# A change to a kernel

A Trainium2 kernel in raw Bass. Each change is traced through the code before it is run; then its result is given, and at the end why.

## The inputs

From the reference program:

~~~python
D_MODEL = 1024
BATCH = 1
SEQ = 256
DEPTH = 1
DEC_BATCH = 8
DEC_SEQ = 1
PAST_LEN = 2048
PAGE_SIZE = 128
D_CONV = D_MODEL
CONV_W = 3
N_RET_HEADS = 4
RET_DK = D_MODEL // N_RET_HEADS
RET_DV = 2 * RET_DK
RET_QK = N_RET_HEADS * RET_DK
RET_VDIM = N_RET_HEADS * RET_DV
RET_CHUNK = 128
ROPE_BASE = 10000.0
N_EXPERTS = 32
TOP_K = 4
D_FF = D_MODEL
SWIGLU_ALPHA = 1.702
SWIGLU_LIMIT = 7.0
EXPERT_BLOCK = 128
NORM_EPS = 1e-5
SPLIT_WIDTHS = (D_CONV, D_CONV, D_CONV, RET_QK, RET_QK, RET_VDIM, RET_VDIM, D_MODEL, D_MODEL)
N_IN_COLS = sum(SPLIT_WIDTHS)
kernel_name = "hybrid_conv_retention_moe_step"
_drawn_inputs = setup_inputs
def setup_inputs(seed: int = 0) -> dict:
    key = jax.random.key(seed)
    ks = jax.random.split(key, 20)
    f32 = jnp.float32
    nrm = lambda k, s, sc: jax.random.normal(k, s, f32) * sc
    return {
        "x_prompt": nrm(ks[0], (BATCH, SEQ, D_MODEL), 1.0),
        "x_sample": nrm(ks[1], (DEC_BATCH, DEC_SEQ, D_MODEL), 1.0),
        "state_conv": nrm(ks[2], (DEPTH, DEC_BATCH, CONV_W - 1, D_CONV), 0.5),
        "state_ret": nrm(ks[3], (DEPTH, DEC_BATCH, N_RET_HEADS, RET_DK, RET_DV), 0.1),
        "norm1": 1.0 + nrm(ks[4], (DEPTH, D_MODEL), 0.02),
        "w_in": nrm(ks[5], (DEPTH, D_MODEL, N_IN_COLS), D_MODEL ** -0.5),
        "conv_w": nrm(ks[6], (DEPTH, CONV_W, D_CONV), CONV_W ** -0.5),
        "w_a": nrm(ks[7], (DEPTH, D_CONV, D_MODEL), D_CONV ** -0.5),
        "w_b": nrm(ks[8], (DEPTH, RET_VDIM, D_MODEL), RET_VDIM ** -0.5),
        "w_o": nrm(ks[9], (DEPTH, D_MODEL, D_MODEL), D_MODEL ** -0.5),
        "norm2": 1.0 + nrm(ks[10], (DEPTH, D_MODEL), 0.02),
        "w_router": nrm(ks[11], (DEPTH, D_MODEL, N_EXPERTS), D_MODEL ** -0.5),
        "b_router": nrm(ks[12], (DEPTH, N_EXPERTS), 0.01),
        "w_e1": nrm(ks[13], (DEPTH, N_EXPERTS, D_MODEL, 2 * D_FF), D_MODEL ** -0.5),
        "b_e1": nrm(ks[14], (DEPTH, N_EXPERTS, 2 * D_FF), 0.02),
        "w_e2": nrm(ks[15], (DEPTH, N_EXPERTS, D_FF, D_MODEL), D_FF ** -0.5),
        "b_e2": nrm(ks[16], (DEPTH, N_EXPERTS, D_MODEL), 0.02),
        "norm_f": 1.0 + nrm(ks[17], (D_MODEL,), 0.02),
    }
def setup_inputs(seed=0):
    import zlib
    import numpy as np
    out = dict(_drawn_inputs(seed))
    spreads = {}
    factors = {'b_router': 2.813, 'b_e1': 5.501, 'b_e2': 6.277, 'norm_f': 2.87}
    for name, (base, spread) in spreads.items():
        noise = np.random.default_rng([zlib.crc32(name.encode()), seed]).standard_normal(out[name].shape)
        drawn = base * np.exp(spread * noise) if base else spread * noise
        out[name] = __import__('jax').numpy.asarray(drawn.astype(out[name].dtype))
    for name, factor in factors.items():
        out[name] = (out[name] * factor).astype(out[name].dtype)
    return out
~~~

## The kernel

This version passes the check below. Parts that the changes do not touch are left out, as marked.

~~~python
import concourse.bass as bass
from concourse import mybir
from contextlib import ExitStack
import numpy as np
F32 = mybir.dt.float32
BF16 = mybir.dt.bfloat16
I32 = mybir.dt.int32
ALU = mybir.AluOpType
ACT = mybir.ActivationFunctionType
AX = mybir.AxisListType
D = 1024
LP = 256
NS = 8
T = LP + NS
TT = 3
ROWS = (128, 128, NS)
KD = D // 128
H = 4
DK = D // H
DV = 2 * DK
NV = DV // 128
PAST = 2048
E = 32
TOP = 4
SLOTS = 64
PAIRS = E // 2
MAX_ROUNDS = -(-T // SLOTS)
ALPHA = 1.702
LIMIT = 7.0
EPS = 1e-5
PRIMED = 1
ADDS = 5
ADD_BANKS = (3, 6, 7, 4, 2)
TURN_BANKS = (5, 3)
Y_BANKS = (4, 2)
ADD_TILES = ((0, 0), (0, 1), (1, 0), (1, 1))
TILE_ORDER = (2, 0, 1)
EARLY = 128 + NS
TURNED_AT = (0, EARLY, 128)
# ... lines 40 to 45 stand in the diff
W1_CHUNKS = 4
W2_CHUNKS = W1_CHUNKS // 2
W1_KS, W2_FS = KD // W1_CHUNKS, KD // W2_CHUNKS
PAIR_CHUNKS = 2 * (W1_CHUNKS + W2_CHUNKS)
WIDE = W1_KS * 2 * D
SLOT_CHUNKS = WIDE // CH
RING_SLOTS = RING // SLOT_CHUNKS
WIDE_SLOTS = RING_SLOTS + 2
FIRST_ORDER = (0, 1, 2, 3, 6, 4, 5, 7, 8, 9, 10, 11)
COUNTED = PAIR_CHUNKS - 4
QUARTERS = 4
QUARTER_BANKS = (2, 0, 1, 2)
EPS_SUM, LAST_SUM, REST_SUM = 3, 4, 5
SQUARES = 6
SPARE_PAIRS = 2
SPARE_PARTS = 5
C_ID = 0
C_TRI = C_ID + 128
C_KDEC = C_TRI + 128
C_SLOT = C_KDEC + 2 * H
C_THR = C_SLOT + SLOTS
C_PICK = C_THR + MAX_ROUNDS
C_COS = C_PICK + E + 2
# ... lines 69 to 76 left out
def shape_constants():
# ... lines 78 to 80 left out
    inv = f(10000.0) ** (-np.linspace(0.0, 1.0, 128, dtype=f))
    ang = (pos[None, :] * inv[:, None]).astype(f)
# ... lines 83 to 95 left out
    c[:, C_SLOT:C_SLOT + SLOTS] = RANKED + np.arange(SLOTS)
    c[:, C_THR:C_THR + MAX_ROUNDS] = np.arange(MAX_ROUNDS) * SLOTS
    for part in range(4):
        c[32 * part:32 * part + E, C_PICK:C_PICK + E + 2] = np.eye(E)[:, np.arange(E + 2) % E]
    return c
def mixer_parts():
    def columns(name, row, c, last):
        return [(name, row + 512 * half, c, last) for half in range(2)]
# ... lines 104 to 119 left out
        for half in range(2):
# ... lines 121 to 131 left out
def round_of_fillings():
    count, nth = [0] * WIDE_SLOTS, {}
# ... lines 134 to 170 left out
DEFERRED = (2, 3)
# ... lines 172 to 175 left out
def mixer_order():
# ... lines 177 to 231 left out
    at = {e: i for i, e in enumerate(order)}
# ... lines 233 to 237 left out
def bank_plan(order):
    count, plan = [0] * 8, {}
    def use(name, bank):
        count[bank] += 1
        plan[name] = (bank, count[bank])
    use("x_sums", SUM_BANK)
    n = 0
    for event in order:
        what, *which = event
        if what in ("proj", "v"):
            use(event, n % PROJ_BANKS)
            n += 1
        elif what == "step" and which[0] % NS == SUMMED - 1:
            use(("rs", which[0] // NS), RS_BANK)
        elif what in ("rsT", "kt"):
            use(event, TURN_BANK)
        elif what in ("sc", "ss"):
            use(event, SUM_BANK)
        elif what in ("out", "st"):
            use((what, which[0], 0), 6)
            use((what, which[0], 1), 7)
        elif what == "ct":
            use(event, 6)
    use(("wo", 2, 0), 4)
    for t in range(2):
        for c in range(2):
            use(("wo", t, c), 2 * t + c)
    use(("hT", 2, 0), 0)
    for n, (t, g) in enumerate([(0, 0), (0, 1), (1, 0), (1, 1)]):
# ... lines 267 to 278 stand in the diff
    plan, uses = bank_plan(order)
    ctx = ExitStack()
    with ctx:
        def sb(name, shape, dt=F32):
            return ctx.enter_context(nc.sbuf_tensor(name, shape, dt))
        def sem(name):
            return ctx.enter_context(nc.semaphore(name))
        ring = sb("ring", [128, RING, CH])
        hx = sb("hx", [128, TT, D])
        cst = sb("cst", [128, N_CONST])
        sums3 = sb("sums3", [128, 2, QUARTERS + 2])
        par = sb("par", [128, KD, N_PAR])
        ones = sb("ones", [128, 128])
        stat = sb("stat", [128, 16])
        router = sb("router", [128, KD, E])
        router_b = sb("router_b", [128, E])
        rg = sb("rg", [128, 2, TT, E + 2])
        rgc = sb("rgc", [128, 2, TT, 2])
        rounds_i = sb("rounds_i", [128, 1], I32)
        hs = sb("hs", [128, D // 4])
        arena = sb("arena", [128, 21700])
        def view(at, *dims):
# ... lines 301 to 324 left out
        st = view(14000, 2, DV)
# ... lines 326 to 342 left out
        xn2 = [view(0, D), cst[:, C_COS:C_COS + D], view(1024, D)]
        hT = view(8704, KD, T)
        ws = view(0, D)
        route = view(14400, 20, E)
        squares2 = [view(10816, D), view(10816 + 3 * D // 2, D), view(18144, D)]
        xp = view(10816, 3 * 2 * D // 2).bitcast(BF16).rearrange("p (t n d) -> p t n d", n=3, t=2)
# ... lines 349 to 353 left out
        xps = view(13888, D // 2).bitcast(BF16)
        P = view(2048, TT * 2 * SLOTS // 2).bitcast(BF16).rearrange("p (t s) -> p t s", s=SLOTS)
# ... lines 356 to 369 left out
        P32 = view(10560, 2, SLOTS)
# ... lines 371 to 379 left out
        tri_b = sb("tri_b", [128, 128], BF16)
        ones_b = sb("ones_b", [128, 128], BF16)
        sel_b = sb("sel_b", [128, TT, E], BF16)
# ... lines 383 to 385 left out
        psum = [ctx.enter_context(nc.psum_tensor(f"bank{n}", [128, 512], F32)) for n in range(8)]
# ... lines 387 to 390 left out
        slot_no = cst[:, C_SLOT:C_SLOT + SLOTS]
# ... lines 392 to 407 left out
        x_in = [sem(f"x_in{t}") for t in range(TT)]
# ... lines 409 to 434 left out
        h_decode, xps_ready = sem("h_decode"), sem("xps_ready")
        xn2_ready, below_max, gate_exp = sem("xn2_ready"), sem("below_max"), sem("gate_exp")
        selected, routed, rounds_ready = sem("selected"), sem("routed"), sem("rounds_ready")
        first_hot = sem("first_hot")
        cols_ready, pick_ready, pick_read, P_ready = sem("cols_ready"), sem("pick_ready"), sem("pick_read"), sem("P_ready")
        gathered, xg_lo, xg_hi = sem("gathered"), sem("xg_lo"), sem("xg_hi")
# ... lines 441 to 452 left out
        def fill(pe, name):
            bank, n = plan[name]
            if n > 1:
                pe.wait_ge(emptied[bank], n - 1)
            return psum[bank]
        def fills(ins, name):
            ins.then_inc(filled[plan[name][0]], 1)
        def read(eng, name):
            bank, n = plan[name]
            eng.wait_ge(filled[bank], n)
            return psum[bank]
        def empties(ins, name):
            ins.then_inc(emptied[plan[name][0]], 1)
        def was_read(eng, name):
            bank, n = plan[name]
            eng.wait_ge(emptied[bank], n)
# ... lines 469 to 488 left out
        def _(sp):
# ... lines 490 to 496 left out
            def load_raw(half):
                sp.dma_start(x_raw[:, 4 * half:4 * half + 4, :], a["x_turned"][:, 4 * half:4 * half + 4, :]).then_inc(raw_in[half], 16)
# ... lines 499 to 501 left out
            sp.dma_start(par[:, :, :], a["rows"]).then_inc(par_in, 16)
# ... lines 503 to 518 left out
            def used(it, n):
                if n < 2 * W1_CHUNKS:
                    e, part = divmod(n, W1_CHUNKS)
                    if part == W1_CHUNKS - 1:
                        sp.wait_ge(up_done, 2 * it + (e + 1))
                    else:
                        sp.wait_ge(chunk_used, COUNTED * it + ((W1_CHUNKS - 1) * e + part + 1))
                else:
                    e, part = divmod(n - 2 * W1_CHUNKS, W2_CHUNKS)
                    if part == W2_CHUNKS - 1:
                        sp.wait_ge(down_done, 2 * it + (e + 1))
                    else:
                        sp.wait_ge(chunk_used, COUNTED * it + (2 * (W1_CHUNKS - 1) + (W2_CHUNKS - 1) * e + part + 1))
            def load_spare(pair, parts):
                src = w_pairs[pair, PAIR_CHUNKS // 2 - 1][:, WIDE:2 * WIDE]
                for part in parts:
                    if part < len(spare):
                        dst, c = spare[part], slice(D * part, D * (part + 1))
                    else:
                        at = D * len(spare) + 512 * (part - len(spare))
                        dst, c = (spare_low, spare_high)[part - len(spare)], slice(at, at + 512)
                    sp.dma_start(dst, src[:, c]).then_inc(spare_in, 16)
            def load_pair(it, pair, number, fresh=False):
# ... lines 542 to 560 left out
                for n in FIRST_ORDER if number == 0 else range(PAIR_CHUNKS):
# ... lines 562 to 571 left out
                    dst = slots[at]
# ... lines 573 to 578 left out
                    elif not is_wide(number):
                        if number == 0 and fresh and n == WIDE_SLOTS:
                            was_filled(sp, ("st", DEFERRED[0], 1))
                            sp.wait_ge(xn2_ready, 4)
# ... lines 583 to 587 left out
                        sp.dma_start(dst, mine).then_inc(slot_in[at], 16)
                        if number == 0 and fresh and n == 4:
                            was_filled(sp, ("hT", 2, 0))
                            sp.wait_ge(xn2_ready, 1)
# ... lines 592 to 596 left out
            def load_tail(it):
                used(it, PAIR_CHUNKS - 1)
                sp.dma_start(tail, a["tail"]).then_inc(tail_in, 16)
                sp.dma_start(nfb, a["norm_f"].rearrange("(o n) -> o n", o=1).to_broadcast([128, D])).then_inc(tail_in, 16)
# ... lines 601 to 633 left out
        def _(pool):
            pool.memset(stat[:, :], 1.0).then_inc(const_set, 1)
            pool.memset(ones[:, :], 1.0).then_inc(const_set, 1)
            pool.memset(rg[:, :, :, :], 0.0).then_inc(const_set, 1)
# ... lines 638 to 641 left out
            pool.memset(ones_b[:, :], 1.0).then_inc(const_set, 1)
            pool.memset(hs[:, :], 0.0).then_inc(hs_zero, 1)
            src = a["state_ret"][0]
            total = H * NS
# ... lines 646 to 651 left out
            def load_v(n):
# ... lines 653 to 657 left out
                pool.dma_start(vb[n % 2], v_dram[h, b:b + 1, :].to_broadcast([128, DV])).then_inc(vb_in[n % 2], 16)
            was_filled(pool, order[1])
            pool.dma_start(router[:, :, :], a["w_router"][0].rearrange("(k p) e -> p k e", p=128)).then_inc(router_in, 16)
            pool.dma_start(router_b[:, :], a["b_router"].to_broadcast([128, E])).then_inc(router_in, 16)
# ... lines 662 to 675 left out
            for n in range(3):
                pool.wait_ge(S_out[n], 16 * len(range(n, total, 3)))
# ... lines 678 to 684 left out
            pool.dma_start(b1[0:E, :], a["b_e1"][0]).then_inc(late_in, 16)
            pool.dma_start(b2[0:E, :], a["b_e2"][0]).then_inc(late_in, 16)
            pool.dma_start(n2b[:, :], a["norm2"][0:1, :].to_broadcast([128, D])).then_inc(late_in, 16)
# ... lines 688 to 693 left out
            pool.tensor_copy(pick[:, :, :], cst[:, C_PICK:C_PICK + 2].rearrange("p (e o) -> p e o", o=1)
                             .to_broadcast([128, 2, SLOTS])).then_inc(pick_ready, 1)
            pool.memset(xps[:, :], 0.0).then_inc(parts_zero, 1)
            def rest(i):
                part, t, lo, hi = SPLITS[i]
# ... lines 699 to 701 left out
                if part == 0:
                    src, dst = xn2[t][0:n, lo:hi], xn2[t][0:n, lo:hi]
                else:
                    src, dst = xn2[t][0:n, lo:hi], xp[:, t, 2, lo:hi] if t < 2 else sample_part[0:n, 2, :]
                    pool.wait_ge(rest_ready, SPLITS.index((0, t, lo, hi)) + 1)
                pool.tensor_tensor(dst, src, is_part, ALU.subtract).then_inc(rest_ready, 1)
            for i in range(4):
                rest(i)
            pool.wait_ge(gathered, 2 + PRIMED)
# ... lines 711 to 715 left out
            with pool.Fori(0, rounds) as r:
                with pool.Fori(0, PAIRS) as pair:
                    it = r * PAIRS + pair
                    e = 2 * pair + 2
                    pool.wait_ge(P_ready, 2 * it + (2 + PRIMED))
                    pool.tensor_copy(rgc[:, :, :, :], rg[:, :, :, bass.ds(e, 2)]).then_inc(cols_ready, 1)
                    pool.wait_ge(pick_read, it + (1 + PRIMED))
                    pool.tensor_copy(pick[:, :, :],
                                     cst[:, bass.ds(e + C_PICK, 2)].rearrange("p (e o) -> p e o", o=1)
                                     .to_broadcast([128, 2, SLOTS])).then_inc(pick_ready, 1)
# ... lines 726 to 737 left out
        def _(ac):
            for primed in (xg_lo,):
                ac.sem_inc(primed, PRIMED)
# ... lines 741 to 743 left out
            for half in range(2):
                ac.wait_ge(raw_in[half], 16)
# ... lines 746 to 749 left out
            for event in order:
# ... lines 751 to 795 left out
                elif what == "out":
                    for g in range(2):
                        use = ("out", h, g)
# ... lines 799 to 808 left out
                elif what == "st":
                    for g in range(2):
                        use = ("st", h, g)
# ... lines 812 to 817 left out
                    ac.dma_start(o["ret_prompt"][0, 0, h].rearrange("(k p) v -> p k v", p=128), st[:, :, :]).then_inc(st_out, 16)
# ... lines 819 to 841 left out
                elif what == "proj":
# ... lines 843 to 853 left out
                    elif name in ("ga", "gb"):
# ... lines 855 to 859 left out
                        dst = (gas if name == "ga" else gbs)[:, 4 * g + j, :]
# ... lines 861 to 866 left out
            def split(part, t, lo=0, hi=D):
                n = ROWS[t]
                if part == 0:
                    ac.wait_ge(xn2_ready, TILE_ORDER.index(t) + 1 + (1 if lo else 0))
                else:
                    ac.wait_ge(rest_ready, SPLITS.index((0, t, lo, hi)) + 1)
                dst = xp[:, t, part, lo:hi] if t < 2 else sample_part[0:n, part, :]
                ac.activation(dst, xn2[t][0:n, lo:hi], ACT.Copy).then_inc(part_ready, 1)
            use = ("wo", 2, 0)
# ... lines 876 to 896 left out
            for part in range(3):
                ac.activation(xps[32 * part:32 * part + NS, :], sample_part[0:NS, part, :], ACT.Copy).then_inc(xps_ready, 1)
            for c in range(2):
                was_read(ac, ("wo", 1, c))
            ac.wait_ge(xps_ready, 3)
# ... lines 902 to 904 left out
            def low_half(g):
                ac.wait_ge(gathered, 2 * g + (1 + PRIMED))
                ac.activation(xgT[:, 0:4, :], psum[6][:, :].rearrange("p (k s) -> p k s", k=4), ACT.Copy).then_inc(xg_lo, 1)
            def state_half(i, g):
                ac.activation(st_kept[i][:, g, :], read(ac, ("st", DEFERRED[i], g))[:, :], ACT.Copy).then_inc(kept_read, 1)
            ac.wait_ge(xn2_ready, 4)
# ... lines 911 to 914 left out
            ac.activation(route[:, 3:6, :], route[:, 3:6, :], ACT.Exp).then_inc(gate_exp, 1)
# ... lines 916 to 923 left out
            def square(t, q):
                dst = unused_squares[2 * q + t] if q < 2 else squares3[:, 2 * (q - 2) + t, :]
# ... lines 926 to 928 left out
            with ac.Fori(0, rounds) as r:
                def expert_pair(pair, last=False):
                    it = r * PAIRS + pair
                    ac.wait_ge(pg_turned, it + (1 + PRIMED))
                    ac.wait_ge(pad_zero, 1)
                    ac.activation(pgT[:, 0:T], psum[TURN_BANKS[0]][:, 0:T], ACT.Copy).then_inc(pgT_ready, 1)
                    for e in range(2):
# ... lines 936 to 942 left out
                        ac.activation(actT[:, e, :], psum[TURN_BANKS[e]][:, :], ACT.Copy).then_inc(actT_ready, 1)
# ... lines 944 to 973 left out
            ac.activation(stat[:, 7:8], psum[3][:, 0:1], ACT.Sqrt, scale=1.0 / D, bias=stat[:, 15:16]).then_inc(hs_root, 1)
# ... lines 975 to 984 left out
        def _(v):
            steps = [0]
            for primed in (P_ready, xg_hi):
                v.sem_inc(primed, PRIMED)
            v.sem_inc(added, ADDS)
            def own(ins):
                steps[0] += 1
                ins.then_inc(dve, 1)
            def settle():
                v.wait_ge(dve, steps[0])
# ... lines 995 to 1013 left out
            def mean_to(src, dst, out_sem):
                v.tensor_scalar(dst, src, 1.0 / D, EPS, ALU.mult, ALU.add).then_inc(out_sem, 1)
# ... lines 1016 to 1028 left out
            v.tensor_tensor(x_squares[:, 0, :], x_squares[:, 0, :], x_squares[:, 1, :], ALU.add).then_inc(x_summed, 1)
# ... lines 1030 to 1042 left out
            def rotate(event):
                _, (name, g), j = event
                dst, cs, sn = (qT, cos, sin) if name == "q" else (kT, cosk, sink)
# ... lines 1046 to 1056 left out
                v.tensor_tensor(dst[:, j - 1, :], rot[:, 0, :], rot[:, 1, :], ALU.subtract).then_inc(qk_ready, 1)
                v.tensor_tensor(dst[:, j, :], rot[:, 2, :], rot[:, 3, :], ALU.add).then_inc(qk_ready, 1)
# ... lines 1059 to 1061 left out
            for event in order:
                what, *which = event
                if what == "prep":
# ... lines 1065 to 1070 left out
                    v.scalar_tensor_tensor(S[n % 3][:, 1, :], vb[n % 2], ks[:, h % 2, NS + b:NS + b + 1],
                                           S[n % 3][:, 1, :], ALU.mult, ALU.add).then_inc(S_new, 1)
                elif what == "dot":
# ... lines 1074 to 1076 left out
                    v.scalar_tensor_tensor(rq[:, n % SUMMED, :], S[n % 3][:, 1, :], qv[:, h % 2, NS + b:NS + b + 1],
                                           rq[:, n % SUMMED, :], ALU.mult, ALU.add).then_inc(rq_ready, 1)
# ... lines 1079 to 1088 left out
                elif what == "sqr":
                    h = which[0]
                    v.wait_ge(sq_ready, h + 1)
                    v.tensor_tensor(sq[:, 0:2, :], sq[:, 0:2, :], sq[:, 2:4, :], ALU.add).then_inc(sq_half, 1)
                    v.wait_ge(sq_half, h + 1)
                    v.tensor_tensor(sq[:, 0, :], sq[:, 0, :], sq[:, 1, :], ALU.add).then_inc(sq_sum, 1)
# ... lines 1095 to 1115 left out
                elif what == "sc":
                    h = which[0]
                    bank = read(v, event)
# ... lines 1119 to 1121 left out
                    empties(v.tensor_tensor(sc[:, LP:384], bank[:, LP:384], mask(h, 128), ALU.mult), event)
                elif what == "taps":
# ... lines 1124 to 1127 left out
                    for j in range(4):
                        was_read(v, ("proj", ("ch", g), j))
                    settle()
# ... lines 1131 to 1134 left out
                    settle()
                    for j in range(4):
                        own(v.scalar_tensor_tensor(cv[:, j, 0:LP], U[:, j, 1:LP + 1], tap(j, 1), cv[:, j, 0:LP], ALU.mult, ALU.add))
                        own(v.scalar_tensor_tensor(cv[:, j, LP:T], old[:, j, 1, :], tap(j, 1), cv[:, j, LP:T], ALU.mult, ALU.add))
                    settle()
                    for j in range(4):
                        own(v.scalar_tensor_tensor(cv[:, j, :], U[:, j, 2:T + 2], tap(j, 2), cv[:, j, :], ALU.mult, ALU.add))
                    settle()
                elif what == "proj":
                    (name, g), j = which
                    if name in ("q", "k"):
# ... lines 1146 to 1152 left out
                        if (name, g, j) == ("q", 0, 3):
                            v.wait_ge(cst_in[0], 16)
                            own(v.tensor_copy(tri_b[:, :], tri))
                    elif name == "g":
                        v.wait_ge(gate_sig, 4 * g + j + 1)
                        bank = psum[plan[event][0]]
                        empties(v.tensor_tensor(sg[:, g % 2, j, :], sg[:, g % 2, j, :], bank[:, 0:T], ALU.mult), event)
                        if j == 3:
                            for i in range(4):
                                was_read(v, ("proj", (name, g), i))
                    elif name == "ch":
                        bank = read(v, event)
                        was_read(v, ("proj", ("cc", g), j))
# ... lines 1166 to 1169 left out
                            was_filled(v, ("ct", 0))
                        empties(v.tensor_tensor(U[:, j, 2:T + 2], bank[:, 0:T], cc[:, j, :], ALU.mult), event)
                    elif name == "cb":
                        bank = read(v, event)
                        empties(v.tensor_tensor(aT[:, 4 * g + j, :], bank[:, 0:T], cv[:, j, :], ALU.mult), event)
                    elif name == "wa":
                        bank = read(v, event)
                        was_read(v, ("proj", ("ga", g), j))
                        empties(v.tensor_tensor(merged[:, 4 * g + j, :], gas[:, 4 * g + j, :], bank[:, 0:T], ALU.mult), event)
                        if (g, j) == (1, 3):
                            prepare_experts()
                    elif name == "wb":
                        bank = read(v, event)
                        was_read(v, ("proj", ("gb", g), j))
                        empties(v.tensor_tensor(gbs[:, 4 * g + j, :], gbs[:, 4 * g + j, :], bank[:, 0:T], ALU.mult), event)
                        was_read(v, event)
                        was_read(v, ("proj", ("wa", g), j))
                        v.tensor_tensor(merged[:, 4 * g + j, :], merged[:, 4 * g + j, :], gbs[:, 4 * g + j, :], ALU.add)\
                            .then_inc(merged_ready, 1)
            def turned(t, g):
                n = ROWS[t]
                use = ("hT", t, g)
# ... lines 1192 to 1200 stand in the diff
            def logits(t):
                n = ROWS[t]
# ... lines 1203 to 1220 stand in the diff
                                       ALU.mult, ALU.mult).then_inc(xn2_ready, 1)
            for t in TILE_ORDER:
                n = ROWS[t]
                v.wait_ge(x_in[t], 16)
                if t < 2:
                    for c in range(2 if t == 0 else 1):
                        bank = read(v, ("wo", t, c))
                        empties(v.tensor_tensor(hx[0:n, t, 512 * c:512 * (c + 1)], hx[0:n, t, 512 * c:512 * (c + 1)],
                                                bank[0:n, :], ALU.add), ("wo", t, c))
                        if (t, c) == (1, 0):
                            turned(2, 0)
                            turned(0, 0)
                            turned(1, 0)
                            empties(v.tensor_copy(early, read(v, "early_logits")[:, 0:EARLY]), "early_logits")
                else:
                    was_read(v, ("wo", 2, 0))
                    v.tensor_tensor(hx[0:n, t, :], hx[0:n, t, :], ws[0:n, :], ALU.add).then_inc(h_decode, 1)
                    v.wait_ge(h_decode, 1)
                    v.wait_ge(late_in, 48)
                    own(v.memset(route[:, :, :], 0.0))
                if t == 1:
                    read(v, "logits")
                    own(logits(2))
                    empties(logits(0), "logits")
                    was_read(v, "logits")
                    settle()
                    for u in (2, 0):
                        own(v.max(top8[:, u, :], L[:, u, :]))
                    settle()
                    choose((2, 0), slice(0, 3, 2))
# ... lines 1251 to 1256 stand in the diff
                v.wait_ge(root2, TILE_ORDER.index(t) + 1)
                own(v.reciprocal(stat[:, 9 + t:10 + t], stat[:, 6 + t:7 + t]))
                settle()
                if t != 1:
                    scaled(t, 0, D)
            scaled(1, 0, D // 2)
            read(v, "last_logits")
            empties(logits(1), "last_logits")
            was_read(v, "last_logits")
            own(v.max(top8[:, 1, :], L[:, 1, :]))
            settle()
# ... lines 1268 to 1282 stand in the diff
            was_read(v, "rank")
# ... lines 1284 to 1291 stand in the diff
            own(v.tensor_scalar(below, cst[:, C_THR:C_THR + MAX_ROUNDS], fullest, None, ALU.is_lt))
            settle()
            own(v.reduce_sum(n_rounds, below, AX.X))
            v.tensor_tensor(ex, L, wide(top8[:, :, 0:1]), ALU.subtract).then_inc(below_max, 1)
            settle()
            v.tensor_copy(rounds_i[:, :], n_rounds).then_inc(rounds_ready, 1)
            def high_half(g):
                v.wait_ge(gathered, 2 * g + (2 + PRIMED))
                v.tensor_copy(xgT[:, 4:8, :], psum[7][:, :].rearrange("p (k s) -> p k s", k=4)).then_inc(xg_hi, 1)
            high_half(0)
            v.wait_ge(gate_exp, 1)
            own(v.tensor_tensor(ex, ex, sel_b[:, :, :], ALU.mult))
            settle()
            own(v.reduce_sum(total, ex, AX.X))
            settle()
            own(v.reciprocal(inv, total))
            settle()
            own(v.tensor_tensor(rg[:, 1, 0:2, 0:E], ex[:, 0:2, :], inv[:, 0:2, :].to_broadcast([128, 2, E]), ALU.mult))
            own(v.tensor_scalar(rg[0:NS, 1, 2, 0:E], ex[0:NS, 2, :], inv[0:NS, 2, :], None, ALU.mult))
            settle()
            own(v.tensor_scalar(rg[:, 0, :, E:E + 2], rg[:, 0, :, 0:2], float(SLOTS), None, ALU.subtract))
            own(v.tensor_copy(rg[:, 1, :, E:E + 2], rg[:, 1, :, 0:2]))
            v.wait_ge(P_ready, 1 + PRIMED)
            settle()
            v.sem_inc(routed, 1)
            for t in range(TT):
                ins = v.tensor_tensor(Pg[:, 2 * t:2 * t + 2, :], P[:, 2 * t:2 * t + 2, :], first_pair(1, t), ALU.mult)
                if t < 2:
                    own(ins)
            ins.then_inc(P_ready, 1)
            v.wait_ge(rounds_ready, 1)
            rounds = v.value_load(rounds_i[0:1, 0:1], min_val=1, max_val=MAX_ROUNDS)
            slots = slot_no.rearrange("p (o s) -> p o s", o=1).to_broadcast([128, 2 * TT, SLOTS])
            def per_slot(n):
                return rgc[:, n, :, :].rearrange("p t (e o) -> p (t e) o", o=1).to_broadcast([128, 2 * TT, SLOTS])
            def one_hots(g, it):
                v.wait_ge(cols_ready, g)
                v.wait_ge(gathered, 2 * g + PRIMED)
                v.tensor_tensor(P, slots, per_slot(0), ALU.is_equal).then_inc(P_ready, 1)
                v.wait_ge(P_ready, 2 * g + (1 + PRIMED))
                v.wait_ge(pg_turned, it + PRIMED)
                v.tensor_tensor(Pg, P, per_slot(1), ALU.mult).then_inc(P_ready, 1)
            def add_results(n):
                v.wait_ge(combined, ADDS * n + 1)
                v.tensor_tensor(hs[:, :], hs[:, :], psum[ADD_BANKS[0]][:, 0:256], ALU.add).then_inc(added, 1)
                for i, (t, c) in enumerate(ADD_TILES):
                    v.wait_ge(combined, ADDS * n + (i + 2))
                    v.tensor_tensor(hx[:, t, 512 * c:512 * (c + 1)], hx[:, t, 512 * c:512 * (c + 1)],
                                    psum[ADD_BANKS[i + 1]][:, :], ALU.add).then_inc(added, 1)
                v.wait_ge(added, ADDS * n + 2 * ADDS)
            def activate(it, e):
                v.wait_ge(up_done, 2 * it + (e + 1))
                v.tensor_scalar(gcl, psum[2 * e][:, :], LIMIT, None, ALU.min).then_inc(g_clip, 1)
                if e == 1:
                    v.wait_ge(act_turned, 2 * it + 1)
                v.tensor_scalar(ucl, psum[2 * e + 1][:, :], LIMIT, -LIMIT, ALU.min, ALU.max).then_inc(u_clip, 1)
                v.wait_ge(g_clip, 2 * it + e + 1)
                v.wait_ge(u_clip, 2 * it + e + 1)
                v.scalar_tensor_tensor(ucl, ucl, 1.0, gcl, ALU.add, ALU.mult).then_inc(ug_ready, 1)
# ... lines 1351 to 1353 left out
            def expert_pair(r, pair, first=False, last=False):
# ... lines 1355 to 1363 left out
                for e in range(1 if last else 2):
                    v.wait_ge(down_done, 2 * it + e + 1)
                    v.tensor_copy(ysb[SLOTS * e:SLOTS * (e + 1), 0:512], psum[Y_BANKS[e]][0:64, :]).then_inc(y_ready, 1)
            def add_quarter(r, it, q):
                for t in range(2):
# ... lines 1369 to 1372 left out
                    v.tensor_tensor(by_quarter[:, t, :, q, :], by_quarter[:, t, :, q, :],
                                    bank_of_quarter(t, q).rearrange("p (c n) -> p c n", c=2),
                                    ALU.add).then_inc(quarter_added if q < 2 else added, 1)
            def last_columns(r, it):
# ... lines 1377 to 1383 left out
                v.tensor_tensor(hs[:, :], hs[:, :], psum[ADD_BANKS[0]][:, 0:256], ALU.add).then_inc(added, 1)
                v.wait_ge(quarter_squared, SQUARES * r + 2 * SQUARES)
                v.reduce_sum(sums3[:, :, REST_SUM:REST_SUM + 1], sums3[:, :, 0:EPS_SUM + 1], AX.X).then_inc(mean3, 1)
# ... lines 1387 to 1407 left out
        def _(pe):
            at = [0]
            for primed in (pg_turned, gathered, pick_read):
                pe.sem_inc(primed, PRIMED)
# ... lines 1412 to 1450 left out
            for event in order:
# ... lines 1452 to 1521 left out
                elif what == "step":
                    n = which[0]
                    h, last_b = divmod(n, NS)
                    use = ("rs", h)
# ... lines 1526 to 1559 left out
            def out_product(t, c, ks=range(KD)):
                bank = fill(pe, ("wo", t, c)) if ks[0] == 0 else psum[plan["wo", t, c][0]]
# ... lines 1562 to 1564 left out
                if ks[-1] == KD - 1:
                    fills(ins, ("wo", t, c))
            def turn(t, g):
                rows = ROWS[t]
                if t == 2:
                    pe.wait_ge(h_decode, 1)
                else:
                    was_read(pe, ("wo", t, g))
                bank = fill(pe, ("hT", t, g))
                for i in range(4 if t < 2 else KD):
                    k = 4 * g + i
                    ins = pe.transpose(bank[:, rows * i:rows * (i + 1)], hx[0:rows, t, 128 * k:128 * (k + 1)],
                                       ident[0:rows, 0:rows])
                fills(ins, ("hT", t, g))
            def route_logits(t, ks=range(KD)):
                if t == 1 and ks[0] == 0:
                    fill(pe, "last_logits")
                rows = ROWS[t]
                for g in range(2 if t < 2 else 1):
                    if 4 * g in ks:
                        was_read(pe, ("hT", t, g))
                for k in ks:
                    ins = pe.matmul(psum[plan[bank_of_logits(t)][0]][0:rows, E * t:E * (t + 1)], hT[:, k, TURNED_AT[t]:TURNED_AT[t] + rows],
                                    router[:, k, :], start=k == 0, stop=k == KD - 1)
                return ins
            def early_logits():
                for t, g in ((2, 0), (0, 0), (0, 1)):
                    was_read(pe, ("hT", t, g))
                bank = fill(pe, "early_logits")
# ... lines 1594 to 1596 left out
                fills(ins, "early_logits")
            def logits_of_rows():
                was_read(pe, "early_logits")
                bank = fill(pe, "logits")
                for t in (0, 2):
                    ins = pe.matmul(bank[0:ROWS[t], E * t:E * (t + 1)], early[:, TURNED_AT[t]:TURNED_AT[t] + ROWS[t]],
                                    cst[:, C_PICK:C_PICK + E], start=True, stop=True)
                fills(ins, "logits")
            def final_states(first, last):
                pe.wait_ge(kept_in, 32 * len(DEFERRED))
                for step in range(first, last):
                    i, g, t = step // 4, step // 2 % 2, step % 2
                    use = ("st", DEFERRED[i], g)
                    bank = fill(pe, use) if t == 0 else psum[plan[use][0]]
                    ins = pe.matmul(bank[:, :], k_kept[i][:, t, 128 * g:128 * (g + 1)], v_kept[i][:, t, :],
                                    start=t == 0, stop=t == 1)
                    if t == 1:
                        fills(ins, use)
            bank = fill(pe, ("wo", 2, 0))
            for k in range(KD):
                pe.wait_ge(merged_ready, k + 1)
                for j in range(4):
                    w = weight(n + 2 * (j // 2) + k // 4, k % 4)[:, 256 * (j % 2):256 * (j % 2 + 1)]
                    ins = pe.matmul(bank[32 * j:32 * j + NS, 0:256], merged[:, k, LP:T], w, start=k == 0, stop=k == KD - 1)
            fills(ins, ("wo", 2, 0))
            out_product(0, 0)
            out_product(0, 1)
            out_product(1, 0)
            for t, g in ((2, 0), (0, 0), (0, 1), (1, 0)):
                turn(t, g)
            out_product(1, 1, range(0, 4))
            pe.wait_ge(router_ready, 1)
            early_logits()
            route_logits(1, range(0, 4))
# ... lines 1631 to 1673 stand in the diff
            pe.wait_ge(kept_read, 2)
            pe.wait_ge(emptied[1], uses[1])
            def gather(g):
                pe.wait_ge(P_ready, 2 * g + (1 + PRIMED))
                pe.wait_ge(xg_lo, g + PRIMED)
                pe.wait_ge(xg_hi, g + PRIMED)
                for half in range(2):
                    for k in range(4 * half, 4 * half + 4):
                        out = psum[6 + half][:, 128 * (k % 4):128 * (k % 4 + 1)]
                        for t in range(2):
                            for part in range(3):
                                pe.matmul(out, xp[:, t, part, 128 * k:128 * (k + 1)], P[:, 2 * t:2 * t + 2, :],
                                          start=t == 0 and part == 0, stop=False)
                        ins = pe.matmul(out, xps[:, 128 * k:128 * (k + 1)], P[:, 4:6, :], start=False, stop=True)
                    ins.then_inc(gathered, 1)
            def combine(n):
                pe.wait_ge(y_ready, 2 * n + 2)
                pe.wait_ge(y_hi_ready, 2 * n + 2)
                for j in range(4):
                    ins = pe.matmul(psum[ADD_BANKS[0]][32 * j:32 * (j + 1), 0:256], pgT[:, LP:LP + 32],
                                    ysb[:, 256 * j:256 * (j + 1)], start=True, stop=True)
                ins.then_inc(combined, 1)
                for i, (t, c) in enumerate(ADD_TILES):
                    pe.matmul(psum[ADD_BANKS[i + 1]][:, :], pgT[:, 128 * t:128 * (t + 1)], ysb[:, 512 * c:512 * (c + 1)],
                              start=True, stop=True).then_inc(combined, 1)
            def expert_pair(r, pair, number, loops=0):
# ... lines 1700 to 1715 left out
                def first_layer(e, ks):
                    for k in ks:
                        if e == 0 and k in (0, 4):
                            pe.wait_ge(xg_hi if k else xg_lo, g + (1 + PRIMED))
# ... lines 1720 to 1722 left out
                        for q in range(2):
                            for side in range(2):
                                out = psum[2 * e + q][64 * side:64 * (side + 1), :]
# ... lines 1726 to 1734 left out
                if first:
                    first_layer(0, range(-1, KD))
                    pe.wait_ge(added, ADDS * it + ADDS)
                    final_states(4, 8)
# ... lines 1739 to 1742 left out
                pe.wait_ge(P_ready, 2 * g + (2 + PRIMED))
                for t, n in enumerate(ROWS):
                    ins = pe.transpose(psum[TURN_BANKS[0]][:, 128 * t:128 * t + n],
# ... lines 1746 to 1779 left out
                def last_columns():
                    for q in range(QUARTERS):
# ... lines 1782 to 1789 left out
                        for f in range(KD):
                            if f % 4 == 0:
                                part = 2 * (q % 2) + f // 4
                                if part < W2_FS - 1:
                                    pe.wait_ge(piece[W2_CHUNKS + q // 2][part], 16 * r + 16)
# ... lines 1795 to 1812 left out
                def combine_quarter(q):
                    if q == 0:
                        pe.wait_ge(y_ready, 2 * it + 1)
                        pe.wait_ge(y_hi_ready, 2 * it + 1)
                        pe.wait_ge(xg_lo, it + (2 + PRIMED))
                        pe.wait_ge(xg_hi, it + (2 + PRIMED))
# ... lines 1819 to 1849 left out
            pe.matmul(psum[3][:, 0:1], same_row, stat[:, 4:5], start=True, stop=True).then_inc(hs_summed, 1)
# ... lines 1851 to 1870 left out
~~~

## The check

Each version is built for the chip and then run in the instruction-level simulator with its race detector on. The run must end, and the outputs must be finite and agree with the reference within bounds. A version can fail by a data race, a semaphore race, a deadlock, NaN or inf, wrong values, a read of memory that it has not written, or a refusal by the build. The simulator fills memory that was never written with NaN and refuses most reads of bytes that still belong to an earlier tile.

## Change 1, to the kernel above

~~~diff
--- before.py
+++ after.py
@@ -40,6 +40,7 @@
 SPLITS = ((0, 2, 0, D), (0, 0, 0, D), (1, 2, 0, D), (1, 0, 0, D),
           (0, 1, 0, D // 2), (0, 1, D // 2, D), (1, 1, 0, D // 2), (1, 1, D // 2, D))
 RANKED = 4096.0
+NO_LOGIT = 3.0e38
 RING = 12
 CH = 2048
 MIXER_CHUNKS = 5 * RING
@@ -267,12 +268,13 @@
         use(("hT", t, g), 5 + n % 3)
     use("early_logits", 4)
     use("logits", 1)
-    use("last_logits", 6)
+    use("last_logits", 0)
+    use("first_rank", 2)
     use("rank", 2)
     use("count", 1)
     for i, h in enumerate(DEFERRED):
-        use(("st", h, 0), (0, 3)[i])
-        use(("st", h, 1), (4, 2)[i])
+        use(("st", h, 0), (4, 3)[i])
+        use(("st", h, 1), (0, 2)[i])
     return plan, count
 def build(nc, a, o):
     order = mixer_order()
@@ -1192,9 +1194,9 @@
                 k = 4 if t < 2 else KD
                 empties(v.tensor_copy(hT[:, 4 * g:4 * g + k, TURNED_AT[t]:TURNED_AT[t] + n],
                                       read(v, use)[:, 0:k * n].rearrange("p (k q) -> p k q", k=k)), use)
-            L, ex, gt, eq, ceq = (route[:, 3 * i:3 * i + 3, :] for i in range(5))
+            L, ex, gt = (route[:, 3 * i:3 * i + 3, :] for i in range(3))
             top8 = route[:, 18, 0:8 * TT].rearrange("p (t i) -> p t i", t=TT)
-            count, total, inv = (route[:, 19, 3 * i:3 * i + 3].rearrange("p (t o) -> p t o", o=1) for i in range(3))
+            total, inv = (route[:, 19, 3 * i:3 * i + 3].rearrange("p (t o) -> p t o", o=1) for i in range(2))
             fullest, n_rounds, below = route[:, 19, 12:13], route[:, 19, 13:14], route[:, 19, 16:16 + MAX_ROUNDS]
             def wide(x):
                 return x.to_broadcast([128, TT, E])
@@ -1203,18 +1205,17 @@
                 return v.scalar_tensor_tensor(L[0:n, t, :], psum[plan[bank_of_logits(t)][0]][0:n, E * t:E * (t + 1)],
                                               stat[0:n, 9 + t:10 + t], router_b[0:n, :], ALU.mult, ALU.add)
             def choose(tiles, some):
-                kth = top8[:, some, TOP - 1:TOP].to_broadcast([128, len(tiles), E])
-                own(v.tensor_tensor(gt[:, some, :], L[:, some, :], kth, ALU.is_gt))
-                own(v.tensor_tensor(eq[:, some, :], L[:, some, :], kth, ALU.is_equal))
-                settle()
-                own(v.reduce_sum(count[:, some, :], gt[:, some, :], AX.X))
+                own(v.memset(top8[:, some, TOP:8], NO_LOGIT))
                 settle()
                 for t in tiles:
-                    own(v.tensor_tensor_scan(ceq[:, t, :], ones[:, 0:E], eq[:, t, :], count[:, t, :], ALU.mult, ALU.add))
+                    own(v.match_replace(gt[:, t, :], top8[:, t, :], L[:, t, :], NO_LOGIT))
                 settle()
-                own(v.scalar_tensor_tensor(ceq[:, some, :], ceq[:, some, :], float(TOP), eq[:, some, :], ALU.is_le, ALU.mult))
-                settle()
-                v.tensor_tensor(sel_b[:, some, :], gt[:, some, :], ceq[:, some, :], ALU.add).then_inc(selected, 1)
+                v.tensor_tensor(sel_b[:, some, :], gt[:, some, :], L[:, some, :], ALU.not_equal).then_inc(selected, 1)
+            def first_pair(n, t):
+                return rg[:, n, t, 0:2].rearrange("p (e o) -> p e o", o=1).to_broadcast([128, 2, SLOTS])
+            def hot(dst, t):
+                return v.tensor_tensor(dst, slot_no.rearrange("p (o s) -> p o s", o=1).to_broadcast([128, 2, SLOTS]),
+                                       first_pair(0, t), ALU.is_equal)
             def scaled(t, lo, hi):
                 n = ROWS[t]
                 v.scalar_tensor_tensor(xn2[t][0:n, lo:hi], hx[0:n, t, lo:hi], stat[0:n, 9 + t:10 + t], n2b[0:n, lo:hi],
@@ -1251,6 +1252,10 @@
                     v.wait_ge(selected, 1)
                     bank = read(v, ("wo", 1, 1))
                     empties(v.tensor_tensor(hx[:, 1, 512:1024], hx[:, 1, 512:1024], bank[:, :], ALU.add), ("wo", 1, 1))
+                    bank = read(v, "first_rank")
+                    empties(v.scalar_tensor_tensor(rg[:, 0, 0, 0:E], bank[:, 0:E], RANKED, sel_b[:, 0, :], ALU.add, ALU.mult), "first_rank")
+                    was_read(v, "first_rank")
+                    hot(P[:, 0:2, :], 0).then_inc(first_hot, 1)
                     turned(1, 1)
                 v.wait_ge(sumsq2, TILE_ORDER.index(t) + 1)
                 mean_to(stat[:, t:t + 1], stat[:, 3 + t:4 + t], mean2)
@@ -1268,15 +1273,8 @@
             choose((1,), slice(1, 2))
             scaled(1, D // 2, D)
             bank = read(v, "rank")
-            own(v.scalar_tensor_tensor(rg[:, 0, 0:2, 0:E], bank[:, 0:2 * E].rearrange("p (t e) -> p t e", e=E), RANKED,
-                                       sel_b[:, 0:2, :], ALU.add, ALU.mult))
+            own(v.scalar_tensor_tensor(rg[:, 0, 1, 0:E], bank[:, E:2 * E], RANKED, sel_b[:, 1, :], ALU.add, ALU.mult))
             settle()
-            def first_pair(n, t):
-                return rg[:, n, t, 0:2].rearrange("p (e o) -> p e o", o=1).to_broadcast([128, 2, SLOTS])
-            def hot(dst, t):
-                return v.tensor_tensor(dst, slot_no.rearrange("p (o s) -> p o s", o=1).to_broadcast([128, 2, SLOTS]),
-                                       first_pair(0, t), ALU.is_equal)
-            hot(P[:, 0:2, :], 0).then_inc(first_hot, 1)
             hot(P32, 1).then_inc(first_hot, 1)
             empties(v.scalar_tensor_tensor(rg[0:NS, 0, 2, 0:E], bank[0:NS, 2 * E:3 * E], RANKED, sel_b[0:NS, 2, :],
                                            ALU.add, ALU.mult), "rank")
@@ -1284,8 +1282,9 @@
             own(v.tensor_copy(rg[32:32 + NS, 0, 2, 0:E], rg[0:NS, 0, 2, 0:E]))
             own(v.tensor_copy(rg[64:64 + NS, 0, 2, 0:E], rg[0:NS, 0, 2, 0:E]))
             settle()
-            own(hot(P[:, 2:4, :], 1))
-            hot(P[:, 4:6, :], 2).then_inc(P_ready, 1)
+            hot(P[:, 4:6, :], 2).then_inc(first_hot, 1)
+            v.wait_ge(first_hot, 4)
+            hot(P[:, 2:4, :], 1).then_inc(P_ready, 1)
             bank = read(v, "count")
             empties(v.reduce_max(fullest, bank[:, 0:E], AX.X), "count")
             was_read(v, "count")
@@ -1631,43 +1630,52 @@
             out_product(1, 1, range(4, 5))
             logits_of_rows()
             out_product(1, 1, range(5, 8))
+            def rank(bank, t, tiles):
+                for i in tiles:
+                    ins = pe.matmul(bank[0:ROWS[t], E * t:E * (t + 1)], (tri_b if i == t else ones_b)[0:ROWS[i], 0:ROWS[t]],
+                                    sel_b[0:ROWS[i], i, :], start=i == tiles[0], stop=i == tiles[-1])
+                return ins
+            def first_gather(half, tile):
+                for k in range(4 * half, 4 * half + 4):
+                    out, c = psum[6 + half][:, 128 * (k % 4):128 * (k % 4 + 1)], slice(128 * k, 128 * (k + 1))
+                    if tile == 0:
+                        for part in range(3):
+                            pe.matmul(out, xp[:, 0, part, c], P[:, 0:2, :], start=part == 0 and k == 4 * half, stop=False)
+                    elif tile == 1:
+                        pe.matmul(out, xn2[1][:, c], P32, start=False, stop=False)
+                    else:
+                        ins = pe.matmul(out, xps[:, c], P[:, 4:6, :], start=False, stop=k % 4 == 3)
+                if tile == 2:
+                    ins.then_inc(gathered, 1)
+            pe.wait_ge(selected, 1)
+            fills(rank(fill(pe, "first_rank"), 0, (0,)), "first_rank")
             final_states(0, 1)
             turn(1, 1)
-            final_states(1, 2)
-            fills(route_logits(1, range(4, 8)), "last_logits")
-            final_states(2, 4)
-            pe.wait_ge(selected, 2)
-            bank = fill(pe, "rank")
-            for t, rows in enumerate(ROWS):
-                for s in range(t + 1):
-                    ins = pe.matmul(bank[0:rows, E * t:E * (t + 1)], (tri_b if s == t else ones_b)[0:ROWS[s], 0:rows],
-                                    sel_b[0:ROWS[s], s, :], start=s == 0, stop=s == t)
-            fills(ins, "rank")
-            bank = fill(pe, "count")
-            for s in range(TT):
-                ins = pe.matmul(bank[:, 0:E], ones_b[0:ROWS[s], :], sel_b[0:ROWS[s], s, :], start=s == 0, stop=s == TT - 1)
-            fills(ins, "count")
             for b in (6, 7):
                 pe.wait_ge(emptied[b], uses[b])
             pe.wait_ge(rest_ready, 4)
             pe.wait_ge(first_hot, 1)
-            for half in range(2):
-                outs = [(k, psum[6 + half][:, 128 * (k % 4):128 * (k % 4 + 1)]) for k in range(4 * half, 4 * half + 4)]
-                for k, out in outs:
-                    for part in range(3):
-                        pe.matmul(out, xp[:, 0, part, 128 * k:128 * (k + 1)], P[:, 0:2, :],
-                                  start=part == 0 and k == 4 * half, stop=False)
-                if half == 0:
-                    pe.wait_ge(first_hot, 2)
-                    pe.wait_ge(xn2_ready, 4)
-                for k, out in outs:
-                    pe.matmul(out, xn2[1][:, 128 * k:128 * (k + 1)], P32, start=False, stop=False)
-                if half == 0:
-                    pe.wait_ge(P_ready, 1 + PRIMED)
-                    pe.wait_ge(xps_ready, 3)
-                for k, out in outs:
-                    ins = pe.matmul(out, xps[:, 128 * k:128 * (k + 1)], P[:, 4:6, :], start=False, stop=k % 4 == 3)
-                ins.then_inc(gathered, 1)
+            first_gather(0, 0)
+            fills(route_logits(1, range(4, 8)), "last_logits")
+            first_gather(1, 0)
+            final_states(1, 2)
+            pe.wait_ge(selected, 2)
+            bank = fill(pe, "rank")
+            rank(bank, 1, (0, 1))
+            fills(rank(bank, 2, (0, 1, 2)), "rank")
+            bank = fill(pe, "count")
+            for i in range(TT):
+                ins = pe.matmul(bank[:, 0:E], ones_b[0:ROWS[i], :], sel_b[0:ROWS[i], i, :], start=i == 0, stop=i == TT - 1)
+            fills(ins, "count")
+            pe.wait_ge(xn2_ready, 4)
+            pe.wait_ge(first_hot, 2)
+            first_gather(0, 1)
+            pe.wait_ge(xps_ready, 3)
+            pe.wait_ge(first_hot, 3)
+            first_gather(0, 2)
+            first_gather(1, 1)
+            first_gather(1, 2)
+            final_states(2, 4)
             rounds_at = rounds_i[0:1, 0:1]
             pe.wait_ge(rounds_ready, 1)
             rounds = pe.value_load(rounds_at, min_val=1, max_val=MAX_ROUNDS)
~~~

### Trace

1. The diff, hunk by hunk.
   - Constants: `NO_LOGIT = 3.0e38`.
   - `bank_plan`: `last_logits` moves from bank 6 to 0. `first_rank` is new in bank 2, before `rank`. The deferred states go to banks 4, 0 (head 2) and 3, 2 (head 3).
   - Vector, `turned` hunk: `L, ex, gt` keep their rows of `route`. `eq`, `ceq` and `count` go. `total` and `inv` shift to columns 0:3 and 3:6 of row 19.
   - `choose`: a memset of `top8[..., 4:8]`, then `match_replace` into `gt`, then `not_equal` into `sel_b`. `first_pair` and `hot` move up.
   - Vector, t == 1 branch: reads `first_rank`, writes `rg[:, 0, 0, 0:E]` and `P[:, 0:2]`, increments `first_hot`.
   - Vector, rank: only `rg` tile 1 is written, then `hot(P32, 1)`.
   - Vector, last one-hots: `P[:, 4:6]` increments `first_hot`, then a wait on `first_hot` for 4, then `P[:, 2:4]` increments `P_ready`.
   - PE: `rank` and `first_gather` helpers; a new order of ranks, states and gathers.

2. Bank 0 in plan order is `wo(0,0)`, `hT(2,0)`, `last_logits`, `st(2,1)`. `route_logits(1, range(0, 4))` opens `last_logits` through `fill`, which waits for `hT(2,0)` to be emptied. Does anything start in bank 0 before `range(4, 8)` closes that group? `final_states(0, 1)` is step 0 (i=0, g=0, t=0), which is bank 4, and `turn(1, 1)` is bank 5. `final_states(2, 4)` is bank 0, and its `fill` waits for `last_logits` to be emptied. The open group survives.

3. Bank 2 runs `wo(1,0)`, `first_rank`, `rank`, `st(3,1)`, each behind `fill`. Bank 4 holds `early_logits`, then `st(2,0)`, whose step 0 waits for that emptying. Bank 3 holds `wo(1,1)`, then `st(3,0)`. Banks 6 and 7 pass `pe.wait_ge(emptied[b], uses[b])` before `first_gather`. No bank conflict shows.

4. Do the split gathers keep accumulation? In bank 6 the only `start` is k=0, part 0 of tile 0. By the Trainium skill's PSUM page, `first_mm` clears the bits of the whole bank × quadrants, and a later matmul without it overwrites where the bit is clear. Columns for k=1..3 are therefore overwritten first and then added to. No other group opens in banks 6 or 7 between `first_gather(0, 0)` and `first_gather(1, 2)`. Sound.

5. `choose`: `v.max` leaves eight values, and columns 4:8 become 3e38, which is finite in fp32 and absent from `L`. The four largest logits are replaced in `gt`, so `gt` differs from `L` exactly there. `settle()` stands between the memset, the match and the comparison, and another precedes `choose`. Tile 2 rows past 8 hold zeros from the `route` memset, so they are written. The sums of `sel_b` read only `ROWS[i]` partitions. The selection is the same, with finite values.

6. First rank handshake. PE waits `selected` 1, fills `first_rank`, then runs `turn(1, 1)`, which needs `wo(1,1)` emptied. Vector runs `choose((2, 0))`, waits `selected` 1, empties `wo(1,1)`, reads `first_rank`, then calls `turned(1, 1)`. PE issues `first_rank` before `turn(1, 1)`, so no cycle forms. `was_read(v, "first_rank")` orders the write of `rg` before `hot` reads it.

   The write to `P` now comes earlier. Its arena range starts at 2048, and most other arena views are left out. `xn2[2]` ends at 2048. Nothing printed conflicts.

7. Count `first_hot` over the whole run.
   - `hot(P[:, 0:2, :], 0).then_inc(first_hot, 1)` sits in the `t == 1` branch, and `TILE_ORDER` is (2, 0, 1), so it runs once: value 1.
   - `hot(P32, 1).then_inc(first_hot, 1)` runs once: value 2.
   - `hot(P[:, 4:6, :], 2).then_inc(first_hot, 1)` runs once: value 3.

   The next line is `v.wait_ge(first_hot, 4)`. Where would a fourth increment come from?

8. Priming could supply it, but the primed tuples are `(xg_lo,)`, `(P_ready, xg_hi)` and `(pg_turned, gathered, pick_read)`, and `added` gets `ADDS`. `first_hot` is in none of them. The remaining `hot` call is `hot(P[:, 2:4, :], 1)`, which comes after the wait and increments `P_ready`.

   A left-out line could increment it only if the earlier version also had that increment. There PE took `first_hot` 1 as "tile 0 one-hot written" and 2 as "P32 written", against exactly two Vector increments. An extra increment elsewhere would have let those waits pass too early. The two constants match the two increments, so the earlier total was 2 and the new total before the wait is 3.

9. Follow the stop. Vector stands at `first_hot` 4 with the value at 3, so `P[:, 2:4]` is never written and `P_ready` stays at its primed 1. Vector never reads `count` and never writes `rounds_i`, so `rounds_ready` stays 0.

   PE goes further. Its waits on `first_hot` are 1, 2 and 3, all met. With `xn2_ready` 4 and `xps_ready` 3 it finishes both gathers and `final_states(2, 4)`, then stops at `pe.wait_ge(rounds_ready, 1)`. Scalar's `gate_exp` activation needs `ex` from Vector, which increments `below_max` only after the stopped wait. None of these engines can supply the missing increment.

10. Remaining places.
    - SP waits on `was_filled(sp, ("st", DEFERRED[0], 1))`, which now comes after the gathers. The chunks behind it are expert weights, so PE still reaches `final_states(2, 4)`.
    - Pool rewrites `xn2[1]` only after `gathered` reaches 2 + `PRIMED` = 3. `first_gather(0, 2)` makes it 2 and `first_gather(1, 2)` makes it 3, after every PE read of `xn2[1]`.
    - `P32` at 10560 overlaps `hT[:, 7, 8:136]`, the tile 0 and tile 2 columns. The tile 1 logits read from column 136, so this holds.

11. Weighing. Banks, accumulation and selection close on printed lines. The early write of `P` rests partly on unseen views and is at most possible. The wait for a fourth `first_hot` is certain on every schedule, since only three increments precede it and no other is printed. The forecast is a hang, with Vector at `first_hot` and PE at `rounds_ready`.

Verdict before the run: it deadlocks (chance of passing: 3 in 100).

### Result

The version deadlocked.

~~~text
DeadlockException: Deadlock detected!
simulate(): machine quiescent with 20 timeline(s) still parked — deadlock:
  core 0 I-1140: parked on SemWait { wait: SyncWait { sync_type: semaphore, id: 204, ant_name: Some("part_ready"), wait_mode: sem_ge_imm, wait_value: Some(7), wait_reg: None }, receive_overhead_ns: 8 }
  core 0 I-1680: parked on SemWait { wait: SyncWait { sync_type: semaphore, id: 210, ant_name: Some("below_max"), wait_mode: sem_ge_imm, wait_value: Some(1), wait_reg: None }, receive_overhead_ns: 8 }
  core 0 I-209: parked on SemWait { wait: SyncWait { sync_type: semaphore, id: 114, ant_name: Some("chunk_used"), wait_mode: sem_ge_imm, wait_value: Some(1), wait_reg: None }, receive_overhead_ns: 0 }
  core 0 I-2721: parked on SemWait { wait: SyncWait { sync_type: semaphore, id: 215, ant_name: Some("first_hot"), wait_mode: sem_ge_imm, wait_value: Some(4), wait_reg: None }, receive_overhead_ns: 7 }
[cut]
~~~

## Trying a fix

Steps 7 to 9 found this fault: the message's `first_hot` wait with value 4 is I-2721, and only three increments precede it. I-1680 on `below_max` 1 is Scalar's consequence; the list is cut. The wait must count three, matching the printed one-hots.

~~~diff
--- before.py
+++ after.py
@@ -1284,5 +1284,5 @@
             settle()
             hot(P[:, 4:6, :], 2).then_inc(first_hot, 1)
-            v.wait_ge(first_hot, 4)
+            v.wait_ge(first_hot, 3)
             hot(P[:, 2:4, :], 1).then_inc(P_ready, 1)
             bank = read(v, "count")
~~~

The three earlier `hot` calls supply exactly 3, so Vector can write `P[:, 2:4]` and increment `P_ready` after the other one-hots have landed. PE's waits for 1, 2 and 3 keep their counts. The remaining risk is a fault hidden behind the hang: the early write of `P[:, 0:2]` may meet an unseen arena view, or a left-out Scalar read may depend on the old order of states and gathers. Printed bank counts agree, so passing is likely. Chance of passing: 87 in 100.

The patched version passed the check.

The run confirms that three increments are enough for the wait and that no second fault stood behind the hang in the simulator; the patched version was not run on a chip. The patch cures the fault: Vector still waits for the three earlier one-hots before the last one. It gives up no overlap and no part of the change, and the printed waits of PE on `first_hot` need no mending.

## Why change 1 failed

A wait for at least a count can end only if increments that add up to that count, priming included, can run before it ends. Here only three can: that comes from the printed count, and the message confirms that the fourth never came. Before the change Vector had no printed wait on this semaphore, and PE's two waits matched the two increments. A chip would hang as well (not run): the Trainium skill's page on debugging hangs lists an unsatisfiable set of semaphore waits as a usual cause.

The trace in hindsight. The forecast before the first run was right, and by the true cause; the count of step 7 and the primed tuples in step 8 decided it.

Step 8 inferred that left-out lines supply no further increment; the parked wait bears that out. Its reason was too strong: an extra increment lets a wait for at least a count pass too early only when it is ordered neither after that wait nor after the increments that the wait counted, so PE's two old waits did not by themselves exclude a later one.

Step 9's chain through `below_max` is confirmed by I-1680. Its claim that PE stops at `rounds_ready` is not in the uncut message.

Step 6 left the early write of `P` open because most arena views are left out. The patched version keeps that write and passed, which settles it for the simulator only. Step 10's reason that SP does not hold PE back rests partly on left-out lines.

To carry over. When a change alters the increments of a semaphore or the waits on it, count for each wait every increment that can run before that wait ends, priming included, and compare the total with the wait's value.
